# A change to a kernel

A Trainium2 kernel in Tile. Each change is traced through the code before it is run; then its result is given, and at the end why.

## The inputs

From the reference program:

~~~python
D_MODEL = 2048
BATCH = 1
SEQ = 256
DEPTH = 1
D_MIX = D_MODEL
DA_WIDTH = D_MIX // 2
DA_HEADS = 8
DA_HEAD_V = DA_WIDTH // DA_HEADS
DA_HEAD_QK = DA_HEAD_V // 2
GLA_WIDTH = D_MIX - DA_WIDTH
GLA_HEADS = 4
GLA_KEY_DIM = GLA_WIDTH // 2
GLA_HEAD_K = GLA_KEY_DIM // GLA_HEADS
GLA_HEAD_V = GLA_WIDTH // GLA_HEADS
GLA_GATE_RANK = 16
GLA_GATE_NORMALIZER = 16.0
GLA_CHUNK = 64
Q_BLOCK = 128
D_FF = ((8 * D_MODEL // 3 + 255) // 256) * 256
CONV_WIDTH = 3
NORM_EPS = 1e-6
N_MOD = 6
PROJ_SIZES = (DA_WIDTH, DA_WIDTH, DA_WIDTH,
              GLA_KEY_DIM, GLA_KEY_DIM, GLA_WIDTH,
              GLA_WIDTH, GLA_GATE_RANK)
N_PROJ = sum(PROJ_SIZES)
PROJ_SPLITS = tuple(int(s) for s in np.cumsum(PROJ_SIZES)[:-1])
kernel_name = "hybrid_diffattn_gla_convffn_adaln"
_drawn_inputs = setup_inputs
def setup_inputs(seed: int = 0) -> dict:
    key = jax.random.key(seed)
    ks = jax.random.split(key, 20)
    n = jax.random.normal
    f = jnp.float32
    return {
        "x": n(ks[0], (BATCH, SEQ, D_MODEL), f),
        "c": n(ks[1], (BATCH, D_MODEL), f),
        "w_ada": n(ks[2], (DEPTH, D_MODEL, N_MOD * D_MODEL), f) * D_MODEL ** -0.5,
        "b_ada": n(ks[3], (DEPTH, N_MOD * D_MODEL), f) * 0.02,
        "g_mix_norm": 1.0 + 0.02 * n(ks[4], (DEPTH, D_MODEL), f),
        "w_in": n(ks[5], (DEPTH, D_MODEL, N_PROJ), f) * D_MODEL ** -0.5,
        "diff_lambda": 0.1 * n(ks[6], (DEPTH, 4, DA_HEAD_QK), f),
        "g_diff_subln": 1.0 + 0.02 * n(ks[7], (DEPTH, DA_HEAD_V), f),
        "w_gk_up": n(ks[8], (DEPTH, GLA_GATE_RANK, GLA_KEY_DIM), f) * GLA_GATE_RANK ** -0.5,
        "b_gk": 0.02 * n(ks[9], (DEPTH, GLA_KEY_DIM), f),
        "g_gla_norm": 1.0 + 0.02 * n(ks[10], (DEPTH, GLA_HEAD_V), f),
        "w_o": n(ks[11], (DEPTH, D_MIX, D_MODEL), f) * D_MIX ** -0.5,
        "g_ffn_norm": 1.0 + 0.02 * n(ks[12], (DEPTH, D_MODEL), f),
        "w_up": n(ks[13], (DEPTH, D_MODEL, 2 * D_FF), f) * D_MODEL ** -0.5,
        "w_conv": n(ks[14], (DEPTH, CONV_WIDTH, D_FF), f) * CONV_WIDTH ** -0.5,
        "b_conv": 0.02 * n(ks[15], (DEPTH, D_FF), f),
        "w_down": n(ks[16], (DEPTH, D_FF, D_MODEL), f) * D_FF ** -0.5,
        "g_final": 1.0 + 0.02 * n(ks[17], (D_MODEL,), f),
    }
def setup_inputs(seed=0):
    import zlib
    import numpy as np
    out = dict(_drawn_inputs(seed))
    spreads = {}
    factors = {'g_mix_norm': 4.398,
     'g_diff_subln': 62.624,
     'b_gk': 23.42,
     'g_gla_norm': 31.189,
     'g_ffn_norm': 13.275,
     'b_conv': 21.309,
     'g_final': 23.784}
    for name, (base, spread) in spreads.items():
        noise = np.random.default_rng([zlib.crc32(name.encode()), seed]).standard_normal(out[name].shape)
        drawn = base * np.exp(spread * noise) if base else spread * noise
        out[name] = __import__('jax').numpy.asarray(drawn.astype(out[name].dtype))
    for name, factor in factors.items():
        out[name] = (out[name] * factor).astype(out[name].dtype)
    return out
~~~

## The kernel

This version passes the check below.

~~~python
import math
from contextlib import ExitStack
import concourse.bass as bass
from concourse import mybir
from concourse._compat import with_exitstack
F32 = mybir.dt.float32
F32R = mybir.dt.float32r
BF16 = mybir.dt.bfloat16
U8 = mybir.dt.uint8
AF = mybir.ActivationFunctionType
ALU = mybir.AluOpType
AX = mybir.AxisListType
P = 128
T = 256
NTB = T // P
D = 2048
KT = D // P
KGROUPS = (2, 4, 4, 6)
DA_HEADS = 8
GLA_HEADS = 4
D_FF = 5632
NCH = D_FF // 512
FT = D_FF // P
EPS = 1e-6
DA_SCALE = 64 ** -0.5
GLA_SCALE = 128 ** -0.5
LAM_INIT = 0.8 - 0.6 * math.exp(-0.3 * 0)
NLEV = 7
R_LAST, S_GLA, S_DA, R_WO, R_SP, R_UP = 0.4, 3, 5, 0.5, 0.5, 0.15
NSP = 4
C_DQ, C_DK, C_DV, C_GQ, C_GK, C_GV, C_GG, C_LOW = 0, 1024, 2048, 3072, 3584, 4096, 5120, 6144
@with_exitstack
def tile_decoder_layer(
    ctx: ExitStack, tc, x, c, w_ada, b_ada, g_mix_norm, w_in, diff_lambda, g_diff_subln,
    w_gk_up, b_gk, g_gla_norm, w_o, g_ffn_norm, w_up, w_conv, b_conv, w_down, g_final, out,
):
    nc = tc.nc
    PSUM = bass.MemoryType.PSUM
    V, A, G, PE = nc.vector, nc.scalar, nc.gpsimd, nc.tensor
    const = ctx.enter_context(tc.tile_pool(name="const", bufs=1))
    xpool = ctx.enter_context(tc.tile_pool(name="xpool", bufs=1))
    accp = ctx.enter_context(tc.tile_pool(name="accp", bufs=2))
    stage = ctx.enter_context(tc.tile_pool(name="stage", bufs=1))
    ktp = ctx.enter_context(tc.tile_pool(name="ktp", bufs=8))
    RAW, WH, WL = 5, 3, 3
    w_ada_v = w_ada[0].rearrange("(kt p) n -> p kt n", p=P)
    w_in_v = w_in[0].rearrange("(kt p) n -> p kt n", p=P)
    w_o_v = w_o[0].rearrange("(kt p) n -> p kt n", p=P)
    w_up_v = w_up[0].rearrange("(kt p) n -> p kt n", p=P)
    w_down_v = w_down[0].rearrange("(kt p) n -> p kt n", p=P)
    def kt_tile(name):
        return ktp.tile([P, 2, 2, T], F32R, tag="kt", name=name)
    bg, credit, rate = [], [0.0], [0.0]
    def step():
        while bg:
            if next(bg[0][1], "end") != "end":
                return
            bg.pop(0)
    def drain(name):
        while any(n == name for n, _ in bg):
            step()
    def load_unit(view, kt, c0):
        credit[0] += rate[0]
        while credit[0] >= 1.0:
            credit[0] -= 1.0
            step()
        raw = stage.tile([P, 2, 512], F32, tag="raw", name="raw", bufs=RAW)
        nc.sync.dma_start(out=raw, in_=view[:, kt:kt + 2, c0:c0 + 512])
        h = stage.tile([P, 2, 512], F32R, tag="wh", name="wh", bufs=WH)
        l = stage.tile([P, 2, 512], F32R, tag="wl", name="wl", bufs=WL)
        A.activation(h, raw, AF.Copy)
        V.tensor_tensor(l, raw, h, op=ALU.subtract)
        return h, l
    def b_block(ps, view, c0, kts, xt, first, last):
        for kt in kts[::2]:
            h, l = load_unit(view, kt, c0)
            for j in range(2):
                k = kt + j
                for m in range(4):
                    ms = slice(m * P, (m + 1) * P)
                    for i, (w, xx) in enumerate(((h, 0), (h, 1), (l, 0))):
                        PE.matmul(
                            ps[:, m * T:(m + 1) * T], w[:, j, ms], xt[k][:, xx, :],
                            start=(first and k == kts[0] and m % 2 == 0 and i == 0),
                            stop=(last and k == kts[-1] and m % 2 == 1 and i == 2),
                            skip_group_check=True,
                        )
    def a_block(ps, view, c0, kts, xt, first, last, tbs=(0, 1)):
        for kt in kts[::2]:
            h, l = load_unit(view, kt, c0)
            for j in range(2):
                k = kt + j
                for tb in tbs:
                    tsl = slice(tb * P, (tb + 1) * P)
                    for i, (w, xx) in enumerate(((h, 0), (l, 0), (h, 1))):
                        PE.matmul(
                            ps[:, tb * 512:(tb + 1) * 512], xt[k][:, xx, tsl], w[:, j, :],
                            start=(first and k == kts[0] and i == 0),
                            stop=(last and k == kts[-1] and i == 2),
                            skip_group_check=True,
                        )
    ident = const.tile([P, P], F32, name="ident")
    G.memset(ident, 0.0)
    G.affine_select(out=ident, in_=ident, compare_op=ALU.not_equal, fill=1.0, base=0,
                    pattern=[[-1, P]], channel_multiplier=1)
    ones = const.tile([P, P], F32, name="ones")
    V.memset(ones, 1.0)
    EPSN = {P: 0, T: 1, D: 2}
    epsn = const.tile([P, 3], F32, name="epsn")
    for n, i in EPSN.items():
        V.memset(epsn[:, i:i + 1], n * EPS)
    def exp_ln_tables():
        tc.keep_in_program_order(A.preload_act_table_set("natural_log_exp_and_others"))
    def rsqrt_m2(dst, src, n, t):
        A.activation(dst, src, AF.Ln, bias=epsn[:, EPSN[n]:EPSN[n] + 1])
        A.activation(dst, dst, AF.Exp, scale=-0.5)
        V.tensor_tensor(t, dst, dst, op=ALU.mult)
        V.scalar_tensor_tensor(t, src, n * EPS, t, op0=ALU.add, op1=ALU.mult)
        V.scalar_tensor_tensor(dst, t, -3.0, dst, op0=ALU.add, op1=ALU.mult)
    vecs = [c[0], g_mix_norm[0], g_ffn_norm[0]]
    cols = const.tile([P, 3 * KT], F32, name="cols")
    bcol = const.tile([P, 6 * KT], F32, name="bcol")
    nconv = const.tile([P, 4, FT], F32, name="nconv")
    xT = xpool.tile([P, KT, T], F32, name="xT")
    s2 = const.tile([P, KT], F32, name="s2")
    sh2 = const.tile([P, KT], F32, name="sh2")
    gt1 = const.tile([P, KT], F32, name="gt1")
    gt2 = const.tile([P, KT], F32, name="gt2")
    w_ada4 = w_ada_v.rearrange("p kt (s n) -> p kt s n", n=D)
    CK, GM, GF = 0, KT, 2 * KT
    def ada_gen(segs, width, c0, finish, psp):
        n = width * len(segs)
        acc = accp.tile([P, n], F32, tag="acc", name="acc")
        for kt in range(KT):
            raw = stage.tile([P, n], F32, tag="raw", name="raw_a", bufs=RAW)
            if len(segs) > 1:
                nc.sync.dma_start(out=raw.rearrange("p (a b) -> p a b", a=2),
                                  in_=w_ada4[:, kt, segs[0]:segs[1] + 1, c0:c0 + width])
            else:
                nc.sync.dma_start(out=raw, in_=w_ada4[:, kt, segs[0], c0:c0 + width])
            if kt == 0:
                V.tensor_scalar(acc, raw, cols[:, CK:CK + 1], None, op0=ALU.mult)
            else:
                V.scalar_tensor_tensor(acc, raw, cols[:, CK + kt:CK + kt + 1], acc,
                                       op0=ALU.mult, op1=ALU.add)
            yield
        ps = psp().tile([P, 512], F32, tag="ms", name="ps_mod")
        for j in range(n // P):
            PE.matmul(ps[:, j:j + 1], acc[:, j * P:(j + 1) * P], ones[:, 0:1], start=True, stop=True)
        finish(ps)
        yield
    def mod_cols(s_out, sh_out, seg, g_off, k0, n):
        def finish(ps):
            a, b = k0, k0 + n
            V.tensor_tensor(sh_out[:, a:b], ps[:, 0:n], bcol[:, seg * KT + a:seg * KT + b], op=ALU.add)
            V.tensor_tensor(s_out[:, a:b], ps[:, n:2 * n],
                            bcol[:, (seg + 1) * KT + a:(seg + 1) * KT + b], op=ALU.add)
            V.scalar_tensor_tensor(s_out[:, a:b], s_out[:, a:b], 1.0, cols[:, g_off + a:g_off + b],
                                   op0=ALU.add, op1=ALU.mult)
        return finish
    def gate_cols(dst, seg, hf):
        def finish(ps):
            V.tensor_tensor(dst[:, hf * 8:(hf + 1) * 8], ps[:, 0:8],
                            bcol[:, seg * KT + hf * 8:seg * KT + (hf + 1) * 8], op=ALU.add)
        return finish
    def norm_T(tmp, rst, s_col, sh_col, k0, name, gran):
        res = kt_tile(name)
        val = tmp.tile([P, 2, T], F32, tag="xv", name="xv", bufs=2)
        for j in range(0, 2, gran):
            js = slice(j, j + gran)
            V.tensor_tensor(val[:, js], xT[:, k0 + j:k0 + j + gran],
                            rst.unsqueeze(1).to_broadcast([P, gran, T]), op=ALU.mult)
            for i in range(j, j + gran):
                k = k0 + i
                A.activation(val[:, i], val[:, i], AF.Identity, scale=s_col[:, k:k + 1], bias=sh_col[:, k:k + 1])
            A.activation(res[:, 0, js], val[:, js], AF.Copy)
            V.tensor_tensor(res[:, 1, js], val[:, js], res[:, 0, js], op=ALU.subtract)
        return [res[:, :, i] for i in range(2)]
    p1 = ExitStack()
    c1 = p1.enter_context(tc.tile_pool(name="c1", bufs=1))
    prj = p1.enter_context(tc.tile_pool(name="prj", bufs=1))
    t1 = p1.enter_context(tc.tile_pool(name="t1", bufs=1))
    psm = p1.enter_context(tc.tile_pool(name="psm", bufs=2, space=PSUM))
    pss = p1.enter_context(tc.tile_pool(name="pss", bufs=4, space=PSUM))
    tc.keep_in_program_order(A.preload_act_table_set("silu_and_others"))
    colst = t1.tile([3 * KT, P], F32, tag="w4", name="colst", bufs=3)
    bst = t1.tile([6 * KT, P], F32, tag="w4", name="bst", bufs=3)
    for i, v in enumerate(vecs):
        (nc.sync, nc.scalar, nc.scalar)[i].dma_start(
            out=colst[i * KT:(i + 1) * KT], in_=v.rearrange("(r p) -> r p", p=P))
    nc.scalar.dma_start(out=bst, in_=b_ada[0].rearrange("(r p) -> r p", p=P))
    ps = pss.tile([P, 512], F32, tag="ms", name="ps_cols")
    PE.transpose(ps[:, 0:3 * KT], colst, ident[0:3 * KT, 0:3 * KT])
    V.tensor_copy(cols, ps[:, 0:3 * KT])
    A.activation(cols[:, CK:CK + KT], cols[:, CK:CK + KT], AF.Silu)
    exp_ln_tables()
    V.tensor_scalar(cols[:, GM:GM + 2 * KT], cols[:, GM:GM + 2 * KT], -0.5 * math.sqrt(D), None, op0=ALU.mult)
    ps = pss.tile([P, 512], F32, tag="ms", name="ps_bcol")
    PE.transpose(ps[:, 0:6 * KT], bst, ident[0:6 * KT, 0:6 * KT])
    A.activation(bcol, ps[:, 0:6 * KT], AF.Copy)
    xtok = [[ktp.tile([P, D // 2], F32, tag="kt", name=f"xtok{tb}{hf}") for hf in range(2)] for tb in range(NTB)]
    for tb in range(NTB):
        for hf in range(2):
            nc.scalar.dma_start(out=xtok[tb][hf], in_=x[0, tb * P:(tb + 1) * P, hf * 1024:(hf + 1) * 1024])
    rst1 = c1.tile([P, T], F32, name="rst1")
    rst2 = const.tile([P, T], F32, name="rst2")
    ps_r = pss.tile([P, 512], F32, tag="ms", name="ps_r")
    for tb in range(NTB):
        sq = t1.tile([P, D // 2], F32, tag="w4", name="sq", bufs=3)
        sqa = c1.tile([P, 4], F32, name="sqa", bufs=2)
        for hf in range(2):
            tc.keep_in_program_order(
                A.activation(sq, xtok[tb][hf], AF.Square, accum_out=sqa[:, hf:hf + 1]))
        V.tensor_tensor(sqa[:, 0:1], sqa[:, 0:1], sqa[:, 1:2], op=ALU.add)
        rsqrt_m2(sqa[:, 2:3], sqa[:, 0:1], D, sqa[:, 3:4])
        dg = t1.tile([P, P], F32, tag="w4", name="dg", bufs=3)
        V.tensor_scalar(dg, ident, sqa[:, 2:3], None, op0=ALU.mult)
        PE.matmul(ps_r[:, tb * P:(tb + 1) * P], ones, dg, start=True, stop=True)
    A.activation(rst1, ps_r[:, 0:T], AF.Copy)
    for k in range(0, KT, 2):
        ps = pss.tile([P, 512], F32, tag="ms", name="ps_xT")
        for j in range(2):
            for tb in range(NTB):
                PE.transpose(ps[:, j * T + tb * P:j * T + (tb + 1) * P],
                             xtok[tb][k // 8][:, (k % 8 + j) * P:(k % 8 + j + 1) * P], ident)
        A.activation(xT[:, k:k + 2], ps.rearrange("p (a b) -> p a b", b=T), AF.Copy)
    s1 = c1.tile([P, KT], F32, name="s1")
    sh1 = c1.tile([P, KT], F32, name="sh1")
    causal = c1.tile([P, NTB, T], BF16, name="causal")
    wlowh = c1.tile([P, KT, 16], F32R, name="wlowh")
    wlowl = c1.tile([P, KT, 16], F32R, name="wlowl")
    gdiff = c1.tile([P, P], F32, name="gdiff")
    ggla = c1.tile([P, T], F32, name="ggla")
    lam2 = c1.tile([P, 2], F32, name="lam2")
    neglam = c1.tile([P, 1], F32, name="neglam")
    identh = c1.tile([P, DA_HEADS, P], BF16, name="identh")
    cmat = c1.tile([P, NLEV + 2, P], F32R, name="cmat")
    masks = c1.tile([P, NLEV, P], U8, name="masks")
    lowT = c1.tile([32, T], F32, name="lowT")
    def setup_consts():
        dlam = t1.tile([P, 6, 64], F32, tag="w4", name="dlam", bufs=3)
        dl2 = dlam[:, 4:6]
        wlow = t1.tile([P, KT, 16], F32, tag="w4", name="wlow", bufs=3)
        cz = t1.tile([P, NTB, T], F32, tag="w4", name="cz", bufs=3)
        nc.scalar.dma_start(out=wlow, in_=w_in_v[:, :, C_LOW:C_LOW + 16])
        nc.scalar.dma_start(out=gdiff, in_=g_diff_subln[0].partition_broadcast(P))
        nc.scalar.dma_start(out=ggla, in_=g_gla_norm[0].partition_broadcast(P))
        nc.scalar.dma_start(out=dlam[:, 0:4], in_=diff_lambda[0].partition_broadcast(P))
        A.activation(wlowh, wlow, AF.Copy)
        V.tensor_tensor(wlowl, wlow, wlowh, op=ALU.subtract)
        V.tensor_scalar(gdiff, gdiff, -0.5 * (1.0 - LAM_INIT) * math.sqrt(P), None, op0=ALU.mult)
        V.tensor_scalar(ggla, ggla, -0.5 * GLA_SCALE * math.sqrt(T), None, op0=ALU.mult)
        G.memset(lowT, 1.0)
        V.tensor_tensor(dl2, dlam[:, 0:4:2], dlam[:, 1:4:2], op=ALU.mult)
        V.tensor_reduce(lam2, dl2, axis=AX.X, op=ALU.add)
        A.activation(lam2, lam2, AF.Exp)
        V.tensor_tensor(neglam, lam2[:, 1:2], lam2[:, 0:1], op=ALU.subtract)
        V.tensor_scalar(neglam, neglam, -LAM_INIT, None, op0=ALU.add)
        for tb in range(NTB):
            G.iota(cz[:, tb], pattern=[[1, T]], base=-tb * P, channel_multiplier=-1,
                   allow_small_or_imprecise_dtypes=True)
            G.affine_select(out=cz[:, tb], in_=cz[:, tb], compare_op=ALU.is_ge, fill=-1e30,
                            base=tb * P, pattern=[[-1, T]], channel_multiplier=1)
        V.tensor_copy(causal, cz)
        for h in range(DA_HEADS):
            V.tensor_scalar(identh[:, h], ident, 2.0 ** -(h + 1) / DA_SCALE, None, op0=ALU.mult)
        for l in range(NLEV + 2):
            cf = t1.tile([P, P], F32, tag="w4", name="cf", bufs=3)
            G.memset(cf, 1.0)
            if l < NLEV:
                h = 1 << l
                nb = P // (2 * h)
                v = cf.rearrange("p (n two h) -> p n two h", two=2, h=h)
                f, s = v[:, :, 0, :], v[:, :, 1, :]
                G.affine_select(out=s, in_=s, compare_op=ALU.is_ge, fill=0.0, base=h,
                                pattern=[[2 * h, nb], [1, h]], channel_multiplier=-1)
                G.affine_select(out=s, in_=s, compare_op=ALU.is_ge, fill=0.0, base=-h,
                                pattern=[[-2 * h, nb], [0, h]], channel_multiplier=1)
                G.affine_select(out=f, in_=f, compare_op=ALU.is_ge, fill=0.0, base=-1,
                                pattern=[[-2 * h, nb], [-1, h]], channel_multiplier=1)
                G.affine_select(out=f, in_=f, compare_op=ALU.is_ge, fill=0.0, base=h - 1,
                                pattern=[[2 * h, nb], [0, h]], channel_multiplier=-1)
            elif l == NLEV:
                G.affine_select(out=cf, in_=cf, compare_op=ALU.is_ge, fill=0.0, base=-1,
                                pattern=[[-1, P]], channel_multiplier=1)
            else:
                G.affine_select(out=cf, in_=cf, compare_op=ALU.is_ge, fill=0.0, base=0,
                                pattern=[[1, P]], channel_multiplier=-1)
            V.tensor_copy(cmat[:, l], cf)
        for l in range(NLEV):
            h = 1 << l
            nb = P // (2 * h)
            mf = t1.tile([P, P], F32, tag="w4", name="mf", bufs=3)
            G.memset(mf, 0.0)
            s = mf.rearrange("p (n two h) -> p n two h", two=2, h=h)[:, :, 1, :]
            G.memset(s, 1.0)
            G.affine_select(out=s, in_=s, compare_op=ALU.is_ge, fill=0.0, base=0,
                            pattern=[[-2 * h, nb], [0, h]], channel_multiplier=1)
            G.affine_select(out=s, in_=s, compare_op=ALU.is_ge, fill=0.0, base=h - 1,
                            pattern=[[2 * h, nb], [0, h]], channel_multiplier=-1)
            V.tensor_copy(masks[:, l], mf)
    BLOCKS = [
        ("gk", C_GK, True), ("gq", C_GQ, True), ("gv0", C_GV, False), ("gv1", C_GV + 512, False),
        ("gg0", C_GG, False), ("gg1", C_GG + 512, False),
        ("dq0", C_DQ, True), ("dk0", C_DK, True), ("dv0", C_DV, False),
        ("dq1", C_DQ + 512, True), ("dk1", C_DK + 512, True), ("dv1", C_DV + 512, False),
    ]
    pj = {n: prj.tile([P, 1024], F32, name=f"pj_{n}") for n, _, _ in BLOCKS}
    def silu_gates():
        for hp in range(2):
            A.activation(pj[f"gg{hp}"], pj[f"gg{hp}"], AF.Silu)
        exp_ln_tables()
        for hp in range(2):
            gv = pj[f"gg{hp}"].rearrange("p (a b) -> p a b", b=T)
            V.tensor_tensor(gv, gv, ggla.unsqueeze(1).to_broadcast([P, 4, T]), op=ALU.mult)
    lsh = c1.tile([P, NTB, 512], F32R, name="lsh")
    lsl = c1.tile([P, NTB, 512], F32R, name="lsl")
    def log_decay():
        wgk = t1.tile([32, 512], F32, tag="w4", name="wgk", bufs=3)
        G.memset(wgk, 0.0)
        nc.scalar.dma_start(out=wgk[0:16], in_=w_gk_up[0])
        nc.scalar.dma_start(out=wgk[16:17], in_=b_gk[0:1, :])
        for tb in range(NTB):
            ps = pss.tile([P, 512], F32, tag="ms", name="ps_z")
            PE.matmul(ps, lowT[:, tb * P:(tb + 1) * P], wgk, start=True, stop=True)
            e = t1.tile([P, 512], F32, tag="w4", name="lse", bufs=3)
            m = t1.tile([P, 512], F32, tag="w4", name="lsm", bufs=3)
            A.activation(e, ps, AF.Abs)
            V.tensor_scalar(m, ps, 0.0, None, op0=ALU.min)
            A.activation(e, e, AF.Exp, scale=-1.0)
            A.activation(e, e, AF.Ln, bias=1.0)
            V.tensor_tensor(m, m, e, op=ALU.subtract)
            A.activation(lsh[:, tb], m, AF.Copy)
            V.tensor_tensor(lsl[:, tb], m, lsh[:, tb], op=ALU.subtract)
    def finish_T(ps, dst, xi):
        n = ps.shape[1] // T
        pv = ps.rearrange("p (n t) -> p n t", t=T)
        A.activation(dst[:, 0, xi:xi + n], pv, AF.Copy)
        V.tensor_tensor(dst[:, 1, xi:xi + n], pv, dst[:, 0, xi:xi + n], op=ALU.subtract)
    def gla_a(hd):
        hp, hh = hd // 2, hd % 2
        if hd % 2 == 0:
            W = [t1.tile([P, 4, NTB, P], F32, tag=f"W{i}", name=f"W{i}") for i in range(2)]
        else:
            W = [ktp.tile([P, 4, NTB, P], F32, tag="kt", name=f"Wk{i}") for i in range(2)]
        hsl = slice(hd * P, (hd + 1) * P)
        for tb in range(NTB):
            for half in range(2):
                ps = pss.tile([P, 512], F32, tag="ms", name="ps_e")
                if half == 0:
                    parts = [(ps, cmat[:, 0:4])]
                else:
                    parts = [(ps[:, 0:384], cmat[:, 4:7]), (ps[:, 384:512], cmat[:, 7 + tb])]
                for pi, (po, cm) in enumerate(parts):
                    PE.matmul(po, lsh[:, tb, hsl], cm, start=(pi == 0), stop=False, skip_group_check=True)
                    PE.matmul(po, lsl[:, tb, hsl], cm, start=False, stop=(pi == len(parts) - 1),
                              skip_group_check=True)
                A.activation(W[half][:, :, tb], ps.rearrange("p (a b) -> p a b", b=P), AF.Exp, scale=1.0 / 16.0)
        qv = pj["gq"][:, hd * T:(hd + 1) * T]
        kv = pj["gk"][:, hd * T:(hd + 1) * T]
        for l in range(NLEV):
            h = 1 << l
            wl_ = W[l // 4][:, l % 4].rearrange("p a (n two h) -> p a n two h", two=2, h=h)
            for s, src in ((0, kv), (1, qv)):
                sv = src.rearrange("p (a n two h) -> p a n two h", a=2, two=2, h=h)
                V.tensor_tensor(wl_[:, :, :, s], wl_[:, :, :, s], sv[:, :, :, s], op=ALU.mult)
        for tb, src in ((0, kv), (1, qv)):
            V.tensor_tensor(W[1][:, 3, tb], W[1][:, 3, tb], src[:, tb * P:(tb + 1) * P], op=ALU.mult)
        return W
    def gla_b(hd, W, dst):
        hp, hh = hd // 2, hd % 2
        qv = pj["gq"][:, hd * T:(hd + 1) * T]
        kv = pj["gk"][:, hd * T:(hd + 1) * T]
        at = t1.tile([P, 3, P], F32, tag="at", name="at", bufs=2)
        for tb in range(NTB):
            ts_ = slice(tb * P, (tb + 1) * P)
            pa = pss.tile([P, 512], F32, tag="ms", name="ps_a")
            pb = pss.tile([P, 512], F32, tag="ms", name="ps_b")
            PE.matmul(pa[:, 0:P], kv[:, ts_], qv[:, ts_], start=True, stop=True)
            V.tensor_tensor(at[:, tb], pa[:, 0:P], ident, op=ALU.mult)
            for l in range(NLEV):
                pp = (pa if l < 3 else pb)[:, ((l + 1) % 4) * P:((l + 1) % 4 + 1) * P]
                PE.matmul(pp, W[l // 4][:, l % 4, tb], W[l // 4][:, l % 4, tb], start=True, stop=True)
                V.copy_predicated(at[:, tb], masks[:, l], pp)
        pc = pss.tile([P, 512], F32, tag="ms", name="ps_c")
        PE.matmul(pc[:, 0:P], W[1][:, 3, 0], W[1][:, 3, 1], start=True, stop=True)
        A.activation(at[:, 2], pc[:, 0:P], AF.Copy)
        po = pss.tile([P, 512], F32, tag="ms", name="ps_o")
        vt = pj[f"gv{hp}"]
        v0, v1 = (vt[:, tb * 512 + hh * T:tb * 512 + (hh + 1) * T] for tb in range(2))
        PE.matmul(po[:, 0:T], at[:, 0], v0, start=True, stop=True, skip_group_check=True)
        PE.matmul(po[:, T:2 * T], at[:, 2], v0, start=False, stop=False, skip_group_check=True)
        PE.matmul(po[:, T:2 * T], at[:, 1], v1, start=False, stop=True, skip_group_check=True)
        o = t1.tile([P, NTB, T], F32, tag="og", name="og", bufs=1)
        ss, rr, rt = (t1.tile([P, NTB], F32, tag=f"ogs{i}", name=f"ogs{i}", bufs=2) for i in range(3))
        sq = t1.tile([P, T], F32, tag="ogq", name="ogq", bufs=1)
        for tb in range(NTB):
            A.activation(sq, po[:, tb * T:(tb + 1) * T], AF.Square, scale=GLA_SCALE, accum_out=ss[:, tb:tb + 1])
        rsqrt_m2(rr, ss, T, rt)
        gt = pj[f"gg{hp}"]
        for tb in range(NTB):
            V.scalar_tensor_tensor(o[:, tb], po[:, tb * T:(tb + 1) * T], rr[:, tb:tb + 1],
                                   gt[:, tb * 512 + hh * T:tb * 512 + (hh + 1) * T],
                                   op0=ALU.mult, op1=ALU.mult)
        pt = pss.tile([P, 512], F32, tag="ms", name="ps_t")
        for i in range(2):
            for tb in range(NTB):
                PE.transpose(pt[:, i * T + tb * P:i * T + (tb + 1) * P], o[:, tb, i * P:(i + 1) * P], ident)
        finish_T(pt, dst, 0)
    def da_a(h):
        b, hb = h // 4, h % 4
        q, k = pj[f"dq{b}"], pj[f"dk{b}"]
        st = t1.tile([P, NTB, 8], F32, tag="st", name="st", bufs=3)
        pt = prj.tile([P, NTB, 2, T], F32, tag=("pj_gv0", "pj_gv1")[h % 2], name="pt")
        ps = [pss.tile([P, 512], F32, tag="ms", name=f"ps_s{m}") for m in range(2)]
        for m in range(2):
            rs = slice(m * 64, (m + 1) * 64)
            for tb in range(NTB):
                n = (tb + 1) * P
                pv = ps[m][:, tb * P:tb * P + n]
                PE.matmul(pv, identh[:, h], causal[:, tb, 0:n], start=(tb == 0), stop=False,
                          skip_group_check=True)
                PE.matmul(pv, q[rs, hb * T + tb * P:hb * T + (tb + 1) * P],
                          k[rs, hb * T:hb * T + n], start=False, stop=(tb == 1), skip_group_check=True)
            for tb in range(NTB):
                n = (tb + 1) * P
                V.tensor_reduce(st[:, tb, m:m + 1], ps[m][:, tb * P:tb * P + n], axis=AX.X, op=ALU.max)
            V.tensor_scalar(st[:, :, m:m + 1], st[:, :, m:m + 1], -DA_SCALE, None, op0=ALU.mult)
            for tb in range(NTB):
                n = (tb + 1) * P
                A.activation(pt[:, tb, m, 0:n], ps[m][:, tb * P:tb * P + n], AF.Exp, scale=DA_SCALE,
                             bias=st[:, tb, m:m + 1], accum_out=st[:, tb, 2 + m:3 + m])
        return st, pt
    def da_b(h, st, ptile, dst):
        b, hb = h // 4, h % 4
        v = pj[f"dv{b}"]
        pd_ps = pss.tile([P, 512], F32, tag="ms", name="ps_pd")
        V.reciprocal(st[:, :, 4:6], st[:, :, 2:4])
        V.scalar_tensor_tensor(st[:, :, 6:7], st[:, :, 5:6], neglam[:, 0:1], st[:, :, 2:3],
                               op0=ALU.mult, op1=ALU.mult)
        for tb in range(NTB):
            n = (tb + 1) * P
            V.scalar_tensor_tensor(ptile[:, tb, 0, 0:n], ptile[:, tb, 1, 0:n], st[:, tb, 6:7],
                                   ptile[:, tb, 0, 0:n], op0=ALU.mult, op1=ALU.add)
        for i, (tb, kb) in enumerate(((0, 0), (1, 0), (1, 1))):
            PE.transpose(pd_ps[:, i * P:(i + 1) * P], ptile[:, tb, 0, kb * P:(kb + 1) * P], ident)
        pdT = t1.tile([P, 3, P], F32, tag="at", name="pdT", bufs=2)
        A.activation(pdT, pd_ps[:, 0:384].rearrange("p (a b) -> p a b", b=P), AF.Copy)
        po = pss.tile([P, 512], F32, tag="ms", name="ps_od")
        v0, v1 = (v[:, tb * 512 + hb * P:tb * 512 + (hb + 1) * P] for tb in range(2))
        PE.matmul(po[:, 0:P], pdT[:, 0], v0, start=True, stop=True, skip_group_check=True)
        PE.matmul(po[:, P:2 * P], pdT[:, 1], v0, start=False, stop=False, skip_group_check=True)
        PE.matmul(po[:, P:2 * P], pdT[:, 2], v1, start=False, stop=True, skip_group_check=True)
        o = t1.tile([P, NTB, P], F32, tag="od", name="od", bufs=2)
        sq = t1.tile([P, P], F32, tag="odq", name="odq", bufs=1)
        ss, rr, rt = (t1.tile([P, NTB], F32, tag=f"ods{i}", name=f"ods{i}", bufs=2) for i in range(3))
        for tb in range(NTB):
            A.activation(sq, po[:, tb * P:(tb + 1) * P], AF.Square, scale=st[:, tb, 4:5],
                         accum_out=ss[:, tb:tb + 1])
        rsqrt_m2(rr, ss, P, rt)
        V.tensor_tensor(rr, rr, st[:, :, 4], op=ALU.mult)
        for tb in range(NTB):
            V.scalar_tensor_tensor(o[:, tb], po[:, tb * P:(tb + 1) * P], rr[:, tb:tb + 1], gdiff,
                                   op0=ALU.mult, op1=ALU.mult)
        pt = pss.tile([P, 512], F32, tag="ms", name="ps_ot")
        for tb in range(NTB):
            PE.transpose(pt[:, tb * P:(tb + 1) * P], o[:, tb], ident)
        finish_T(pt[:, 0:T], dst, hb % 2)
    psp = [pss]
    def get_ps():
        return psp[0]
    KG = [list(range(sum(KGROUPS[:g]), sum(KGROUPS[:g + 1]))) for g in range(len(KGROUPS))]
    for g, kts in enumerate(KG):
        for k0, n in [(k, min(4, kts[-1] + 1 - k)) for k in kts[::4]]:
            bg.append((f"ada1_{g}", ada_gen((0, 1), n * P, k0 * P, mod_cols(s1, sh1, 0, GM, k0, n), get_ps)))
    for hf in range(2):
        bg.append(("gt1", ada_gen((2,), 1024, hf * 1024, gate_cols(gt1, 2, hf), get_ps)))
    for g in range(4):
        bg.append((f"ada2_{g}", ada_gen((3, 4), 512, g * 512, mod_cols(s2, sh2, 3, GF, 4 * g, 4), get_ps)))
    for hf in range(2):
        bg.append(("gt2", ada_gen((5,), 1024, hf * 1024, gate_cols(gt2, 5, hf), get_ps)))
    def n_steps(name):
        return 17 * sum(n == name for n, _ in bg)
    def steps(n):
        for _ in range(n):
            step()
    mixT = [None] * (KT // 2)
    def gla():
        todo = None
        for hd in range(GLA_HEADS + 1):
            W = gla_a(hd) if hd < GLA_HEADS else None
            if todo:
                mixT[4 + todo[0]] = kt_tile(f"mixT{4 + todo[0]}")
                gla_b(*todo, mixT[4 + todo[0]])
            todo = (hd, W)
            steps(S_GLA)
    def da(b):
        todo = None
        for h in list(range(4 * b, 4 * b + 4)) + [None]:
            got = da_a(h) if h is not None else None
            if todo:
                ph = todo[0]
                if ph % 2 == 0:
                    mixT[ph // 2] = kt_tile(f"mixT{ph // 2}")
                da_b(*todo, mixT[ph // 2])
            todo = (h, *got) if got else None
            steps(S_DA)
    setup_consts()
    drain("ada1_0")
    hT = norm_T(t1, rst1, s1, sh1, 0, "hT0", 1)
    for g, kts in enumerate(KG):
        last = g == len(KG) - 1
        rate[0] = R_LAST if last else n_steps(f"ada1_{g + 1}") / (5.0 * len(kts)) + 0.01
        for bi, (n, c0, tr) in enumerate(BLOCKS):
            if not last and bi == 10:
                rate[0] = 0.0
                drain(f"ada1_{g + 1}")
                for k in KG[g + 1][::2]:
                    hT += norm_T(t1, rst1, s1, sh1, k, f"hT{k}", 2)
            ps = psm.tile([P, 1024], F32, tag="mm", name="ps_mm")
            (b_block if tr else a_block)(ps, w_in_v, c0, kts, hT, True, True)
            if g == 0:
                A.activation(pj[n], ps, AF.Copy)
            else:
                V.tensor_tensor(pj[n], ps, pj[n], op=ALU.add)
            if bi == 0:
                ps = pss.tile([P, 512], F32, tag="ms", name="ps_low")
                for k in kts:
                    for i, (w, xx) in enumerate(((wlowh, 0), (wlowh, 1), (wlowl, 0))):
                        PE.matmul(ps[0:16, 0:T], w[:, k, :], hT[k][:, xx, :],
                                  start=(k == kts[0] and i == 0), stop=(k == kts[-1] and i == 2))
                if g == 0:
                    A.activation(lowT[0:16], ps[0:16, 0:T], AF.Copy)
                else:
                    V.tensor_tensor(lowT[0:16], ps[0:16, 0:T], lowT[0:16], op=ALU.add)
                if last:
                    log_decay()
            if last and n == "gg1":
                silu_gates()
                gla()
            if last and n[:2] == "dv":
                da(int(n[2]))
    drain("gt1")
    KO = list(range(8, 16)) + list(range(0, 8))
    ps_q = pss.tile([P, 512], F32, tag="ms", name="ps_q")
    mix = [mixT[k // 2][:, :, k % 2] for k in range(KT)]
    def wo_part(nb, ps, a, b):
        b_block(ps, w_o_v, nb * 512, KO[a:b], mix, a == 0, b == KT)
        if b < KT:
            return
        for m in range(4):
            k = nb * 4 + m
            V.scalar_tensor_tensor(xT[:, k], ps[:, m * T:(m + 1) * T], gt1[:, k:k + 1], xT[:, k],
                                   op0=ALU.mult, op1=ALU.add)
            sq = t1.tile([P, T], F32, tag="ogq", name="sq2", bufs=1)
            A.activation(sq, xT[:, k], AF.Square)
            PE.matmul(ps_q[:, 0:T], ones, sq, start=(k == 0), stop=(k == KT - 1))
    rate[0] = R_WO
    po = [psm.tile([P, 1024], F32, tag="mm", name="ps_o") for _ in range(2)]
    for a, b in ((0, 12), (12, 16)):
        for nb in range(2):
            wo_part(nb, po[nb], a, b)
    for nb in range(2, 4):
        wo_part(nb, psm.tile([P, 1024], F32, tag="mm", name="ps_o"), 0, KT)
    rate[0] = 0.0
    drain("ada2_1")
    rt2 = t1.tile([P, T], F32, tag="ogq", name="rt2", bufs=1)
    rsqrt_m2(rst2, ps_q[:, 0:T], D, rt2)
    h2T = []
    for k in range(0, 8, 2):
        h2T += norm_T(t1, rst2, s2, sh2, k, f"h2T{k}", 1 if k == 0 else 2)
    for j in range(4):
        cst = t1.tile([FT, P], F32, tag="w4", name="cst", bufs=3)
        src = w_conv[0, j] if j < 3 else b_conv[0]
        nc.scalar.dma_start(out=cst, in_=src.rearrange("(r p) -> r p", p=P))
        ps = pss.tile([P, 512], F32, tag="ms", name="ps_cv")
        PE.transpose(ps[:, 0:FT], cst, ident[0:FT, 0:FT])
        A.activation(nconv[:, j], ps[:, 0:FT], AF.Copy)
    p1.close()
    actp = ctx.enter_context(tc.tile_pool(name="actp", bufs=1))
    t2 = ctx.enter_context(tc.tile_pool(name="t2", bufs=1))
    psm = ctx.enter_context(tc.tile_pool(name="psm2", bufs=3, space=PSUM))
    pss = ctx.enter_context(tc.tile_pool(name="pss2", bufs=2, space=PSUM))
    psp[0] = pss
    K0, K1 = list(range(8)), list(range(8, KT))
    spill = []
    rate[0] = R_SP
    for ch in range(NSP):
        sp = actp.tile([P, 2, 1024], F32, tag=f"act{ch}", name=f"spill{ch}")
        for i, base in enumerate((D_FF, 0)):
            ps = psm.tile([P, 1024], F32, tag="mm", name="ps_h")
            b_block(ps, w_up_v, base + ch * 512, K0, h2T, True, True)
            A.activation(sp[:, i], ps, AF.Copy)
        spill.append(sp)
    rate[0] = 0.0
    drain("ada2_3")
    for k in range(8, KT, 2):
        h2T += norm_T(t2, rst2, s2, sh2, k, f"h2T{k}", 2)
    act = []
    rate[0] = R_UP
    for ch in range(NCH):
        part = ch < NSP
        kts = K1 if part else K0 + K1
        psg = psm.tile([P, 1024], F32, tag="mm", name="ps_g")
        b_block(psg, w_up_v, D_FF + ch * 512, kts, h2T, True, True)
        if part:
            V.tensor_tensor(spill[ch][:, 0], psg, spill[ch][:, 0], op=ALU.add)
        gv = (spill[ch][:, 0] if part else psg).rearrange("p (m t) -> p m t", t=T)
        y = t2.tile([P, 4, T], F32, tag="w4", name="y", bufs=3)
        for m in range(4):
            f = ch * 4 + m
            A.activation(y[:, m], gv[:, m], AF.Identity, scale=nconv[:, 2, f:f + 1], bias=nconv[:, 3, f:f + 1])
            for s in (1, 2):
                V.scalar_tensor_tensor(y[:, m, s:T], gv[:, m, 0:T - s], nconv[:, 2 - s, f:f + 1], y[:, m, s:T],
                                       op0=ALU.mult, op1=ALU.add)
        A.activation(y, y, AF.Gelu)
        psu = psm.tile([P, 1024], F32, tag="mm", name="ps_u")
        b_block(psu, w_up_v, ch * 512, kts, h2T, True, True)
        if part:
            V.tensor_tensor(spill[ch][:, 1], psu, spill[ch][:, 1], op=ALU.add)
        uv = spill[ch][:, 1] if part else psu
        V.tensor_tensor(y, uv.rearrange("p (m t) -> p m t", t=T), y, op=ALU.mult)
        a = actp.tile([P, 2, 4, T], F32R, tag=f"act{ch}", name=f"act{ch}")
        A.activation(a[:, 0], y, AF.Copy)
        V.tensor_tensor(a[:, 1], y, a[:, 0], op=ALU.subtract)
        act += [a[:, :, m] for m in range(4)]
    gfin = [ktp.tile([P, D // 2], F32, tag="kt", name=f"gfin{hf}") for hf in range(2)]
    for hf in range(2):
        nc.scalar.dma_start(out=gfin[hf], in_=g_final[hf * 1024:(hf + 1) * 1024].partition_broadcast(P))
        A.activation(gfin[hf], gfin[hf], AF.Copy, scale=-0.5 * math.sqrt(D))
    z = [[ktp.tile([P, D // 2], F32, tag="kt", name=f"z{tb}{hf}") for hf in range(2)] for tb in range(NTB)]
    exp_ln_tables()
    ssq3 = const.tile([P, NTB, 4], F32, name="ssq3")
    ss3, rst3, rt3 = (const.tile([P, NTB], F32, name=n) for n in ("ss3", "rst3", "rt3"))
    KD = list(range(FT))
    for nb in range(4):
        ps = psm.tile([P, 1024], F32, tag="mm", name="ps_d")
        b_block(ps, w_down_v, nb * 512, KD, act, True, True)
        if nb == 0:
            rate[0] = 0.0
            drain("gt2")
        csl = slice(nb % 2 * 512, (nb % 2 + 1) * 512)
        for m in range(4):
            k = nb * 4 + m
            V.scalar_tensor_tensor(xT[:, k], ps[:, m * T:(m + 1) * T], gt2[:, k:k + 1], xT[:, k],
                                   op0=ALU.mult, op1=ALU.add)
        for tb in range(NTB):
            pt = pss.tile([P, 512], F32, tag="ms", name="ps_y")
            for m in range(4):
                PE.transpose(pt[:, m * P:(m + 1) * P], xT[:, nb * 4 + m, tb * P:(tb + 1) * P], ident)
            sq = t2.tile([P, 512], F32, tag="xv", name="sq3", bufs=2)
            A.activation(sq, pt, AF.Square, accum_out=ssq3[:, tb, nb:nb + 1])
            V.tensor_tensor(z[tb][nb // 2][:, csl], pt, gfin[nb // 2][:, csl], op=ALU.mult)
    for tb in range(NTB):
        V.tensor_reduce(ss3[:, tb:tb + 1], ssq3[:, tb], axis=AX.X, op=ALU.add)
        rsqrt_m2(rst3[:, tb:tb + 1], ss3[:, tb:tb + 1], D, rt3[:, tb:tb + 1])
        for hf in range(2):
            hs = slice(hf * 1024, (hf + 1) * 1024)
            zz = z[tb][hf]
            if hf == 0:
                V.tensor_scalar(zz, zz, rst3[:, tb:tb + 1], None, op0=ALU.mult)
            else:
                A.activation(zz, zz, AF.Copy, scale=rst3[:, tb:tb + 1])
            (nc.sync, nc.scalar)[hf].dma_start(out=out[0, tb * P:(tb + 1) * P, hs], in_=zz)
_INS = ['x', 'c', 'w_ada', 'b_ada', 'g_mix_norm', 'w_in', 'diff_lambda', 'g_diff_subln', 'w_gk_up', 'b_gk',
        'g_gla_norm', 'w_o', 'g_ffn_norm', 'w_up', 'w_conv', 'b_conv', 'w_down', 'g_final']
_OUTS = [((1, 256, 2048), 'float32')]
def kernel(**inputs):
    import numpy as _np
    import concourse.bacc as _bacc
    import concourse.tile as _tile
    from concourse import mybir as _mybir
    from concourse.bass_utils import run_bass_kernel_spmd as _run
    nc = _bacc.Bacc("TRN2", target_bir_lowering=False, num_devices=1)
    arrays, args = {}, []
    for name in _INS:
        a = _np.ascontiguousarray(inputs[name])
        arrays[f"in_{name}_dram"] = a
        args.append(nc.dram_tensor(f"in_{name}_dram", a.shape, _mybir.dt.from_np(a.dtype), kind="ExternalInput").ap())
    for i, (shape, dtype) in enumerate(_OUTS):
        dt = _mybir.dt.from_np(_np.dtype(dtype))
        args.append(nc.dram_tensor(f"out_{i}_dram", shape, dt, kind="ExternalOutput").ap())
    with _tile.TileContext(nc) as tc:
        tile_decoder_layer(tc, *args)
    r = _run(nc, [arrays], core_ids=[0])
    got = tuple(r.results[0][f"out_{i}_dram"] for i in range(len(_OUTS)))
    return got[0]
~~~

## The check

Each version is built for the chip and then run in the instruction-level simulator with its race detector on. The run must end, and the outputs must be finite and agree with the reference within bounds. A version can fail by a data race, a semaphore race, a deadlock, NaN or inf, wrong values, a read of memory that it has not written, or a refusal by the build. The simulator fills memory that was never written with NaN and refuses most reads of bytes that still belong to an earlier tile. Tile gives a tile its slot at its first write; tiles of one tag take their slots in the order in which the code first writes them, while other ready work may be reordered; a deadlock over slots is found when the kernel is built.

## Change 1, to the kernel above

~~~diff
--- before.py
+++ after.py
@@ -15,7 +15,7 @@
 NTB = T // P
 D = 2048
 KT = D // P
-KGROUPS = (2, 4, 4, 6)
+KGROUPS = (4, 6, 6)
 DA_HEADS = 8
 GLA_HEADS = 4
 D_FF = 5632
@@ -26,8 +26,9 @@
 GLA_SCALE = 128 ** -0.5
 LAM_INIT = 0.8 - 0.6 * math.exp(-0.3 * 0)
 NLEV = 7
-R_LAST, S_GLA, S_DA, R_WO, R_SP, R_UP = 0.4, 3, 5, 0.5, 0.5, 0.15
+R_LAST, S_GLA, S_DA, R_LATER, R_WO, R_SP, R_UP = 0.4, 3, 3, 0.4, 0.5, 0.5, 0.15
 NSP = 4
+PE_ADA = ()
 C_DQ, C_DK, C_DV, C_GQ, C_GK, C_GV, C_GG, C_LOW = 0, 1024, 2048, 3072, 3584, 4096, 5120, 6144
 @with_exitstack
 def tile_decoder_layer(
@@ -128,6 +129,33 @@
     gt2 = const.tile([P, KT], F32, name="gt2")
     w_ada4 = w_ada_v.rearrange("p kt (s n) -> p kt s n", n=D)
     CK, GM, GF = 0, KT, 2 * KT
+    sel = const.tile([P, 1], F32, name="sel")
+    V.memset(sel, 0.0)
+    for j in range(4):
+        V.memset(sel[32 * j:32 * j + 1], 1.0)
+    def ada_pe(segs, width, c0, finish, psp):
+        n = width * len(segs)
+        half = n // 2
+        ps = [psp().tile([P, 512], F32, tag="ms", name="ps_ada") for _ in range(2)]
+        for kt in range(KT):
+            raw = stage.tile([P, n], F32, tag="raw", name="raw_a", bufs=RAW)
+            nc.sync.dma_start(out=raw.rearrange("p (a b) -> p a b", a=2),
+                              in_=w_ada4[:, kt, segs[0]:segs[1] + 1, c0:c0 + width])
+            j = kt % 4
+            for i in range(2):
+                PE.matmul(ps[i][32 * j:32 * j + 32, 0:half],
+                          cols[:, CK + kt:CK + kt + 1].to_broadcast([P, 32]),
+                          raw[:, i * half:(i + 1) * half], start=(kt < 4), stop=(kt >= KT - 4),
+                          tile_position=(0, 32 * j), skip_group_check=True)
+            yield
+        acc = accp.tile([P, n], F32, tag="acc", name="acc_p")
+        for i in range(2):
+            A.activation(acc[:, i * half:(i + 1) * half], ps[i][:, 0:half], AF.Copy)
+        pc = psp().tile([P, 512], F32, tag="ms", name="ps_mod")
+        for j in range(n // P):
+            PE.matmul(pc[:, j:j + 1], acc[:, j * P:(j + 1) * P], sel, start=True, stop=True)
+        finish(pc)
+        yield
     def ada_gen(segs, width, c0, finish, psp):
         n = width * len(segs)
         acc = accp.tile([P, n], F32, tag="acc", name="acc")
@@ -303,8 +331,8 @@
         ("gk", C_GK, True), ("gq", C_GQ, True), ("gv0", C_GV, False), ("gv1", C_GV + 512, False),
         ("gg0", C_GG, False), ("gg1", C_GG + 512, False),
         ("dq0", C_DQ, True), ("dk0", C_DK, True), ("dv0", C_DV, False),
-        ("dq1", C_DQ + 512, True), ("dk1", C_DK + 512, True), ("dv1", C_DV + 512, False),
     ]
+    LATER = [("dq1", C_DQ + 512, True), ("dk1", C_DK + 512, True), ("dv1", C_DV + 512, False)]
     pj = {n: prj.tile([P, 1024], F32, name=f"pj_{n}") for n, _, _ in BLOCKS}
     def silu_gates():
         for hp in range(2):
@@ -342,7 +370,7 @@
         if hd % 2 == 0:
             W = [t1.tile([P, 4, NTB, P], F32, tag=f"W{i}", name=f"W{i}") for i in range(2)]
         else:
-            W = [ktp.tile([P, 4, NTB, P], F32, tag="kt", name=f"Wk{i}") for i in range(2)]
+            W = [prj.tile([P, 4, NTB, P], F32, tag=f"pj_{n}", name=f"W_{n}") for n in ("dk1", "dv1")]
         hsl = slice(hd * P, (hd + 1) * P)
         for tb in range(NTB):
             for half in range(2):
@@ -367,21 +395,27 @@
         for tb, src in ((0, kv), (1, qv)):
             V.tensor_tensor(W[1][:, 3, tb], W[1][:, 3, tb], src[:, tb * P:(tb + 1) * P], op=ALU.mult)
         return W
-    def gla_b(hd, W, dst):
+    def gla_b(hd, W):
         hp, hh = hd // 2, hd % 2
         qv = pj["gq"][:, hd * T:(hd + 1) * T]
         kv = pj["gk"][:, hd * T:(hd + 1) * T]
         at = t1.tile([P, 3, P], F32, tag="at", name="at", bufs=2)
-        for tb in range(NTB):
-            ts_ = slice(tb * P, (tb + 1) * P)
-            pa = pss.tile([P, 512], F32, tag="ms", name="ps_a")
-            pb = pss.tile([P, 512], F32, tag="ms", name="ps_b")
-            PE.matmul(pa[:, 0:P], kv[:, ts_], qv[:, ts_], start=True, stop=True)
-            V.tensor_tensor(at[:, tb], pa[:, 0:P], ident, op=ALU.mult)
-            for l in range(NLEV):
-                pp = (pa if l < 3 else pb)[:, ((l + 1) % 4) * P:((l + 1) % 4 + 1) * P]
-                PE.matmul(pp, W[l // 4][:, l % 4, tb], W[l // 4][:, l % 4, tb], start=True, stop=True)
-                V.copy_predicated(at[:, tb], masks[:, l], pp)
+        a01 = at[:, 0:2]
+        for e in range(0, NLEV + 1, 2):
+            ps = pss.tile([P, 512], F32, tag="ms", name="ps_a")
+            pv = ps.rearrange("p (e t n) -> p e t n", e=2, t=NTB)
+            for i in range(2):
+                for tb in range(NTB):
+                    if e + i == 0:
+                        lhs, rhs = kv[:, tb * P:(tb + 1) * P], qv[:, tb * P:(tb + 1) * P]
+                    else:
+                        lhs = rhs = W[(e + i - 1) // 4][:, (e + i - 1) % 4, tb]
+                    PE.matmul(pv[:, i, tb], lhs, rhs, start=True, stop=True)
+            for i in range(2):
+                if e + i == 0:
+                    V.tensor_tensor(a01, pv[:, 0], ident.unsqueeze(1).to_broadcast([P, NTB, P]), op=ALU.mult)
+                else:
+                    V.copy_predicated(a01, masks[:, e + i - 1].unsqueeze(1).to_broadcast([P, NTB, P]), pv[:, i])
         pc = pss.tile([P, 512], F32, tag="ms", name="ps_c")
         PE.matmul(pc[:, 0:P], W[1][:, 3, 0], W[1][:, 3, 1], start=True, stop=True)
         A.activation(at[:, 2], pc[:, 0:P], AF.Copy)
@@ -391,7 +425,6 @@
         PE.matmul(po[:, 0:T], at[:, 0], v0, start=True, stop=True, skip_group_check=True)
         PE.matmul(po[:, T:2 * T], at[:, 2], v0, start=False, stop=False, skip_group_check=True)
         PE.matmul(po[:, T:2 * T], at[:, 1], v1, start=False, stop=True, skip_group_check=True)
-        o = t1.tile([P, NTB, T], F32, tag="og", name="og", bufs=1)
         ss, rr, rt = (t1.tile([P, NTB], F32, tag=f"ogs{i}", name=f"ogs{i}", bufs=2) for i in range(3))
         sq = t1.tile([P, T], F32, tag="ogq", name="ogq", bufs=1)
         for tb in range(NTB):
@@ -399,14 +432,18 @@
         rsqrt_m2(rr, ss, T, rt)
         gt = pj[f"gg{hp}"]
         for tb in range(NTB):
-            V.scalar_tensor_tensor(o[:, tb], po[:, tb * T:(tb + 1) * T], rr[:, tb:tb + 1],
-                                   gt[:, tb * 512 + hh * T:tb * 512 + (hh + 1) * T],
+            gsl = gt[:, tb * 512 + hh * T:tb * 512 + (hh + 1) * T]
+            V.scalar_tensor_tensor(gsl, po[:, tb * T:(tb + 1) * T], rr[:, tb:tb + 1], gsl,
                                    op0=ALU.mult, op1=ALU.mult)
+    def gla_T(hd):
+        hp, hh = hd // 2, hd % 2
+        mixT[4 + hd] = kt_tile(f"mixT{4 + hd}")
         pt = pss.tile([P, 512], F32, tag="ms", name="ps_t")
         for i in range(2):
             for tb in range(NTB):
-                PE.transpose(pt[:, i * T + tb * P:i * T + (tb + 1) * P], o[:, tb, i * P:(i + 1) * P], ident)
-        finish_T(pt, dst, 0)
+                c0 = tb * 512 + hh * T + i * P
+                PE.transpose(pt[:, i * T + tb * P:i * T + (tb + 1) * P], pj[f"gg{hp}"][:, c0:c0 + P], ident)
+        finish_T(pt, mixT[4 + hd], 0)
     def da_a(h):
         b, hb = h // 4, h % 4
         q, k = pj[f"dq{b}"], pj[f"dk{b}"]
@@ -431,7 +468,7 @@
                 A.activation(pt[:, tb, m, 0:n], ps[m][:, tb * P:tb * P + n], AF.Exp, scale=DA_SCALE,
                              bias=st[:, tb, m:m + 1], accum_out=st[:, tb, 2 + m:3 + m])
         return st, pt
-    def da_b(h, st, ptile, dst):
+    def da_b(h, st, ptile):
         b, hb = h // 4, h % 4
         v = pj[f"dv{b}"]
         pd_ps = pss.tile([P, 512], F32, tag="ms", name="ps_pd")
@@ -451,7 +488,7 @@
         PE.matmul(po[:, 0:P], pdT[:, 0], v0, start=True, stop=True, skip_group_check=True)
         PE.matmul(po[:, P:2 * P], pdT[:, 1], v0, start=False, stop=False, skip_group_check=True)
         PE.matmul(po[:, P:2 * P], pdT[:, 2], v1, start=False, stop=True, skip_group_check=True)
-        o = t1.tile([P, NTB, P], F32, tag="od", name="od", bufs=2)
+        o = pj[f"dq{b}"][:, hb * T:(hb + 1) * T].rearrange("p (t n) -> p t n", t=NTB)
         sq = t1.tile([P, P], F32, tag="odq", name="odq", bufs=1)
         ss, rr, rt = (t1.tile([P, NTB], F32, tag=f"ods{i}", name=f"ods{i}", bufs=2) for i in range(3))
         for tb in range(NTB):
@@ -462,17 +499,22 @@
         for tb in range(NTB):
             V.scalar_tensor_tensor(o[:, tb], po[:, tb * P:(tb + 1) * P], rr[:, tb:tb + 1], gdiff,
                                    op0=ALU.mult, op1=ALU.mult)
+    def da_T(hp):
+        b, hb = hp // 2, hp % 2 * 2
+        mixT[hp] = kt_tile(f"mixT{hp}")
         pt = pss.tile([P, 512], F32, tag="ms", name="ps_ot")
-        for tb in range(NTB):
-            PE.transpose(pt[:, tb * P:(tb + 1) * P], o[:, tb], ident)
-        finish_T(pt[:, 0:T], dst, hb % 2)
+        for i in range(2):
+            for tb in range(NTB):
+                c0 = (hb + i) * T + tb * P
+                PE.transpose(pt[:, i * T + tb * P:i * T + (tb + 1) * P], pj[f"dq{b}"][:, c0:c0 + P], ident)
+        finish_T(pt, mixT[hp], 0)
     psp = [pss]
     def get_ps():
         return psp[0]
     KG = [list(range(sum(KGROUPS[:g]), sum(KGROUPS[:g + 1]))) for g in range(len(KGROUPS))]
     for g, kts in enumerate(KG):
         for k0, n in [(k, min(4, kts[-1] + 1 - k)) for k in kts[::4]]:
-            bg.append((f"ada1_{g}", ada_gen((0, 1), n * P, k0 * P, mod_cols(s1, sh1, 0, GM, k0, n), get_ps)))
+            bg.append((f"ada1_{g}", (ada_pe if g in PE_ADA else ada_gen)((0, 1), n * P, k0 * P, mod_cols(s1, sh1, 0, GM, k0, n), get_ps)))
     for hf in range(2):
         bg.append(("gt1", ada_gen((2,), 1024, hf * 1024, gate_cols(gt1, 2, hf), get_ps)))
     for g in range(4):
@@ -490,8 +532,7 @@
         for hd in range(GLA_HEADS + 1):
             W = gla_a(hd) if hd < GLA_HEADS else None
             if todo:
-                mixT[4 + todo[0]] = kt_tile(f"mixT{4 + todo[0]}")
-                gla_b(*todo, mixT[4 + todo[0]])
+                gla_b(*todo)
             todo = (hd, W)
             steps(S_GLA)
     def da(b):
@@ -499,20 +540,21 @@
         for h in list(range(4 * b, 4 * b + 4)) + [None]:
             got = da_a(h) if h is not None else None
             if todo:
-                ph = todo[0]
-                if ph % 2 == 0:
-                    mixT[ph // 2] = kt_tile(f"mixT{ph // 2}")
-                da_b(*todo, mixT[ph // 2])
+                da_b(*todo)
+                if b and todo[0] % 2:
+                    da_T(todo[0] // 2)
             todo = (h, *got) if got else None
             steps(S_DA)
     setup_consts()
     drain("ada1_0")
-    hT = norm_T(t1, rst1, s1, sh1, 0, "hT0", 1)
+    hT = []
+    for k in KG[0][::2]:
+        hT += norm_T(t1, rst1, s1, sh1, k, f"hT{k}", 1 if k == 0 else 2)
     for g, kts in enumerate(KG):
         last = g == len(KG) - 1
-        rate[0] = R_LAST if last else n_steps(f"ada1_{g + 1}") / (5.0 * len(kts)) + 0.01
+        rate[0] = R_LAST if last else n_steps(f"ada1_{g + 1}") / (4.0 * len(kts)) + 0.01
         for bi, (n, c0, tr) in enumerate(BLOCKS):
-            if not last and bi == 10:
+            if not last and bi == 8:
                 rate[0] = 0.0
                 drain(f"ada1_{g + 1}")
                 for k in KG[g + 1][::2]:
@@ -538,8 +580,19 @@
             if last and n == "gg1":
                 silu_gates()
                 gla()
-            if last and n[:2] == "dv":
-                da(int(n[2]))
+            if last and n == "dv0":
+                da(0)
+    rate[0] = R_LATER
+    for n, c0, tr in LATER:
+        pj[n] = prj.tile([P, 1024], F32, tag=f"pj_{n}", name=f"pj_{n}")
+        ps = psm.tile([P, 1024], F32, tag="mm", name="ps_mm")
+        (b_block if tr else a_block)(ps, w_in_v, c0, list(range(KT)), hT, True, True)
+        A.activation(pj[n], ps, AF.Copy)
+    da(1)
+    for hd in range(GLA_HEADS):
+        gla_T(hd)
+    for hp in range(2):
+        da_T(hp)
     drain("gt1")
     KO = list(range(8, 16)) + list(range(0, 8))
     ps_q = pss.tile([P, 512], F32, tag="ms", name="ps_q")
~~~

### Trace

1. Hunks, in order.
- `KGROUPS` becomes (4, 6, 6): groups k 0-3, 4-9, 10-15.
- `S_DA` becomes 3; `R_LATER` and `PE_ADA = ()` are added.
- New `sel` [128,1] with five memsets; new `ada_pe`.
- `BLOCKS` shrinks to 9; dq1, dk1, dv1 move to `LATER`.
- `gla_a`: odd-head `W` moves from tag "kt" to tags pj_dk1, pj_dv1.
- `gla_b`: level matmuls are packed four to a PSUM tile, with broadcast `ident` and `masks`.
- Tile `og` is removed; the output goes in place into `pj["gg*"]`; new `gla_T`.
- `da_b` writes `o` into `pj["dq*"]`; new `da_T`.
- The `bg` list chooses `ada_pe` or `ada_gen`.
- `gla` and `da` no longer allocate `mixT`, except through `da_T` for b=1.
- `hT` setup, rate divisor 4.0, drain at `bi == 8`.
- `LATER` loop over all 16 k, then `da(1)`, four `gla_T`, two `da_T`.

2. `ada_pe` and `sel`. `g in PE_ADA` is false for every g, so `ada_pe` is never traced. The first memset writes all of `sel`; the four in the loop write `sel` at partitions 0, 32, 64, 96, one partition each, at quadrant starts on VectorE in SBUF. Nothing reads `sel`.

3. `bg` entries. `kts[::4]` gives (0,4); (4,4),(8,2); (10,4),(14,2). The widest raw is 2·512 = 1024 floats, 4 KiB, as before. Columns 0-15 of `s1` and `sh1` are all covered. With `drain("ada1_0")` ahead of it, `KG[0][::2]` = 0, 2 builds hT 0-3. At g=0, bi=8 the drain precedes norm_T for k = 4, 6, 8; at g=1 for 10, 12, 14. `hT` ends with 16 entries in index order.

4. Tag "kt", 8 slots: can it deadlock now that `LATER` keeps every hT alive?
- xtok takes 4 slots; it is last read by the Squares and the xT transposes, which need no kt slot.
- hT0, 2, 4, 6 take the 4 free slots, and hT8 to hT14 take the released xtok slots. All 8 are then held until the last `LATER` block.
- Between hT14 and the end of `LATER`, `gla_a` now uses prj, and `da(0)` has `if b and ...` false. No kt tile is requested in that span.
- The first mixT write is `da_T(2)` inside `da(1)`, after dv1's `a_block`, whose reads of hT need no mixT.
- Write order: mixT2, 3, 4, 5, 6, 7, 0, 1, which is 8 tiles in 8 freed slots.
- h2T0 to h2T6 come after `wo_part` has read every mix.
The count fits exactly.

5. Tags pj_dk1 and pj_dv1, bufs=1. `W` is [128,4,2,128] fp32 = 4 KiB, equal to a pj tile. The order in `gla` is a0, a1, b0, a2, b1, a3, b2, b3.
- a3 needs the slots of head 1, released by b1, which is written earlier.
- a2 reuses W0/W1 after b0.
- `pj["dk1"]` and `pj["dv1"]` are first written in `LATER`, after b3.
Each release lies earlier in program order than the next first write. prj still holds 12 tags, and t1 loses `og` and `od`, so neither of these two pools grows.

6. `gla_b` packing. `pv` is [128,2,2,128] = 512 floats, one bank. `range(0, 8, 2)` gives e = 0, 2, 4, 6, so e+i runs 0..7.
- e+i=0: k·q diagonal, times `ident`.
- e=0, i=1: level 0, `W[0][:,0,tb]`.
- e=4, i=1: level 4, `W[1][:,0,tb]`.
- e=6, i=1: level 6, `W[1][:,2,tb]`, with `masks[:,6]`.
The index mapping matches the old `W[l//4][:, l%4]` with l = e+i-1.

Do four `start=True` matmuls in one bank spoil each other? The Trainium skill, "PSUM — Partial Sum Buffer", states that the first flag clears bits and not data, so single matmuls on disjoint columns keep their results. All four use 128 contraction rows, so there is one row tile. All four quarters are written before VectorE reads.

The `tensor_tensor` for e+i=0 writes all of `a01` before any predicated copy. Each VectorE instruction has one PSUM input.

7. The broadcast mask. `masks[:, l]` is [128,128] uint8 and is broadcast to [128,2,128] with step 0 on a later dim. Output, mask and source all count 256 elements per partition and all start at partition 0. The element at (p, tb, n) uses mask (p, n), which is what the old per-tb call used. The three views differ in layout: `a01` and `pv[:, i]` are contiguous and could collapse to 256, while the mask cannot. Whether `copy_predicated` accepts that is not in the printed lines, and the Trainium skill does not say. The logical shapes agree.

8. In-place gate. `gsl` covers columns tb·512 + hh·256, 256 wide. For hd=1, tb=1 that is 768..1023 of gg0. It is written by the projection, then by `silu_gates`, and each head reads only its own slice once, with output exactly equal to input. `gla_T` reads c0 = tb·512 + hh·256 + i·128, which is the old `o[:, tb, i*P:...]`. No other tile uses tags pj_gg0 or pj_gg1, so the data stands until `gla_T`.

9. `o` over q. Head h writes `pj["dq b"]` columns hb·256..+256. `da_a(h)` read exactly those columns earlier, and `da_a(h+1)` reads the next 256. Tile orders the write after the matmul reads through the tile's access history.
- `da_T(2)`: b=1, hb = 2%2·2 = 0, called after `da_b(5)`, reads heads 4, 5.
- `da_T(3)`: `hp % 2 * 2` = 2, called after `da_b(7)`, reads columns 512..1023.
- `da_T(0)` and `da_T(1)` read dq0, finished in `da(0)`.
`pt` is fully written (512 columns), so `finish_T` has n=2 and xi=0, and mix k = 2·hp+i is head 2·hp+i, the row block of `w_o` as before.

10. `pt` under tags pj_gv0 and pj_gv1. gv0 and gv1 are released after b1 and b3 of `gla`, ahead of `da(0)`. In `da(1)`, a4 reuses the slot of head 2 and a5 that of head 3, both released in `da(0)`. dv0 is read before `LATER`.

11. `LATER` accumulation. `b_block` with kts 0..15 sets start at k=0, i=0 for m=0 and m=2, one per bank. m=1 and m=3 find cleared bits and overwrite. `a_block` starts once per tb bank. The Copy writes all 1024 columns of `pj[n]` before `da(1)`.

12. Background steps and PSUM "ms". `ada_gen` holds one `acc` at a time and takes `ps_mod` only in its last step. `gla_b` tiles are read directly after writing, so four slots suffice. `ps_q` later holds one, leaving three. Could a generator outlive `p1.close()`? `get_ps` is read at the finishing step, and `drain("gt1")`, `drain("ada2_1")`, `drain("ada2_3")` and `drain("gt2")` still precede their readers. The changed rates only move work between those drains.

13. Weighing. No fault follows from the printed lines. The tightest point is tag "kt", full at 8 hT tiles, which is closed by `if b and todo[0] % 2` and by moving `W` to prj. The riskiest new access is the write of `o` over q, closed by the slice `hb * T:(hb + 1) * T`, read only by the earlier `da_a(h)`. The remaining doubt is builder or simulator acceptance of the broadcast mask in step 7. The forecast is a pass.

Verdict before the run: it passes the check (chance of passing: 77 in 100).

### Result

The version passed the check.

## Why change 1 passed

A near version deadlocked:

~~~text
DeadlockException: Deadlock detected!
Tile cst_5353 (needed by I-5354, InstDMACopy from kernel.py::628) is waiting for a slot of tag 'w4' of pool 't1' (bufs=3); all of that tag's slots are held by cst_5338, cst_5343, cst_5348.
Tile W0_2575 (needed by I-2580, InstActivation from kernel.py::386) is waiting for a slot of tag 'W0' (without tag= or offset=, a tile's tag is its name) of pool 't1' (bufs=1); all of that tag's slots are held by W0_2472.
Tile W1_2576 (needed by I-2586, InstActivation from kernel.py::386) is waiting for a slot of tag 'W1' (without tag= or offset=, a tile's tag is its name) of pool 't1' (bufs=1); all of that tag's slots are held by W1_2473.
[cut]
~~~

From that version to this one:

~~~diff
--- before.py
+++ after.py
@@ -368,5 +368,5 @@
     def gla_a(hd):
         hp, hh = hd // 2, hd % 2
-        if hd != 1:
+        if hd % 2 == 0:
             W = [t1.tile([P, 4, NTB, P], F32, tag=f"W{i}", name=f"W{i}") for i in range(2)]
         else:
~~~

The change holds because the W tiles never ask for a slot that only later code can free. In `gla`, `W = gla_a(hd)` is written before `gla_b(*todo)` of the previous head, so two heads' W pairs are live at once, and each tag has one slot (`bufs=1` for both `t1` and `prj`). The line `if hd % 2 == 0:` alternates them: heads 0 and 2 take W0/W1, heads 1 and 3 take pj_dk1/pj_dv1. Head 2 finds W0/W1 released by `gla_b(0)`, and head 3 finds the prj slots released by `gla_b(1)`.

With `if hd != 1:` heads 2 and 3 both take W0/W1. The message shows `W0_2575` waiting on `W0_2472` and `W1_2576` on `W1_2473`, which is head 3 on head 2, since heads 0 and 2 share W0/W1 in the passing version as well and the one changed line moves only head 3. Head 2's pair is released only after `gla_b(2)`, whose "ms" tiles are first written after the four `ps_e` tiles of `gla_a(3)`. Those four fill `pss` (`bufs=4`), and only the blocked `A.activation(W[half][:, :, tb], ...)` reads them. The message is cut, so that closing link comes from the code and from the check's rule that tiles of one tag are first written in code order. The `cst` wait is likely downstream. The build found the cycle, so no program reached a chip.

The trace in hindsight. Step 5 decided it: it set out the order a0, a1, b0, a2, b1, a3, b2, b3 and showed that a2 and a3 each take slots released earlier in that order, the property the near version broke. Step 4's count stands on recount: 2 + 3 + 3 = 8 hT tiles in 8 "kt" slots. Step 7 rested on unprinted behaviour of `copy_predicated` with a broadcast mask; the pass settles that the build and the simulator accept it, and on a chip it is not run. `ada_pe` is not run.

To carry over. When tiles in a loop that writes item n+1 before it consumes item n are moved between one-slot tags, list the producers and consumers in code order and check that no two consecutive items share a tag.
